# A change to a kernel

A Trainium2 kernel in raw Bass. Each change is traced through the code before it is run; then its result is given, and at the end why.

## The inputs

From the reference program:

~~~python
D_MODEL = 1024
BATCH = 1
SEQ = 2048
DEPTH = 1
DEC_BATCH = 8
DEC_SEQ = 4
PAST_LEN = 8192
PAGE_SIZE = 128
PLE_DIM = 256
EPS = 1e-6
A_HEADS = 4
A_DQK = 128
A_DV = 256
A_QK = A_HEADS * A_DQK
A_WIDTH = A_HEADS * A_DV
CONV_W = 4
CHUNK = 64
FORGET_BIAS = 3.0
B_HEADS = 8
B_KV = 2
B_HD = 128
B_WIDTH = B_HEADS * B_HD
IDX_HEADS = 8
IDX_DIM = 64
TOPK_MAX = 256
Q_BLOCK = 128
IN_SPLITS = (
    ('a_q', A_QK), ('a_k', A_QK), ('a_v', A_WIDTH), ('a_i', A_HEADS), ('a_f', A_HEADS),
    ('a_o', A_WIDTH), ('a_z', A_WIDTH),
    ('b_q', B_WIDTH), ('b_k', B_KV * B_HD), ('b_v', B_KV * B_HD), ('b_iq', IDX_HEADS * IDX_DIM),
    ('b_ik', IDX_DIM), ('b_iw', IDX_HEADS), ('b_z', B_WIDTH),
    ('g_a', D_MODEL), ('g_b', D_MODEL),
)
IN_COLS = sum(n for _, n in IN_SPLITS)
kernel_name = 'hybrid_mlstm_dsa_parallel_decode_step'
~~~

The reference program's inputs, by name, type and shape:

~~~text
x_prompt: float32 [1, 2048, 1024]
x_sample: float32 [8, 4, 1024]
cache_k: float32 [1, 640, 128, 2, 128]
cache_v: float32 [1, 640, 128, 2, 128]
cache_idx_k: float32 [1, 640, 128, 64]
page_table: int32 [8, 64]
state_C: float32 [1, 8, 4, 256, 128]
state_n: float32 [1, 8, 4, 128]
state_m: float32 [1, 8, 4]
state_conv: float32 [1, 8, 3, 1024]
p_prompt: float32 [1, 1, 2048, 256]
p_sample: float32 [1, 8, 4, 256]
w_in: float32 [1, 1024, 9296]
conv_w: float32 [1, 4, 1024]
conv_b: float32 [1, 1024]
if_bias: float32 [1, 8]
norm_a: float32 [1, 1024]
w_a_proj: float32 [1, 1024, 1024]
w_b_proj: float32 [1, 1024, 1024]
w_out: float32 [1, 1024, 1024]
norm_pre: float32 [1, 1024]
norm_post: float32 [1, 1024]
w_ple: float32 [1, 256, 1024]
w_ple_gate: float32 [1, 1024, 1024]
~~~

## The kernel

This version passes the check below. Parts that the changes do not touch are left out, as marked.

~~~python
import math
from contextlib import ExitStack
import concourse.bass as bass
from concourse import mybir
F32 = mybir.dt.float32
BF16 = mybir.dt.bfloat16
I32 = mybir.dt.int32
U32 = mybir.dt.uint32
ALU = mybir.AluOpType
ACT = mybir.ActivationFunctionType
AX_X = mybir.AxisListType.X
P = 128
D = 1024
KT = D // P
SEQ = 2048
NB = SEQ // P
DB, DT = 8, 4
SR = DB * DT
ROWS = SEQ + SR
NT = NB + 1
G = 5
GW = ROWS // G
# ... lines 23 to 31 left out
PLE = 256
# ... lines 33 to 39 left out
CH = 512
ROW_CHUNKS = [C_BK, C_AV, C_AV + CH]
ROW_UNITS = NT * len(ROW_CHUNKS)
TURN_PAIRS = [C_AO + 256 * n for n in range(4)] + [C_AZ + 256 * n for n in range(4)] + \
    [C_BZ + 256 * n for n in range(4)] + [C_GA + 256 * n for n in range(8)]
R_AV, R_BKV = 0, 2 * CH
# ... lines 46 to 66 left out
def load_norm_operands(sp, c, d, done):
    xt, gcol, sconv = norm_operands(c)
    for n in range(2):
        sp.dma_start(xt[n], prompt_tile(d, n)).then_inc(done, 16)
    sp.dma_start(gcol, d["norm_pre"].rearrange("a (t p) -> (a p) t", p=P)).then_inc(done, 16)
    sp.dma_start(sconv, d["state_conv"].rearrange("a b j c -> (a b j) c")).then_inc(done, 16)
def norm_phase(nc, c, d):
    with ExitStack() as ctx:
        sb = lambda name, shape, dt=F32: ctx.enter_context(nc.sbuf_tensor(name, shape, dt))
        sem = phase_semaphores(nc, ctx, "norm")
        xt, gcol, sconv = norm_operands(c)
        xs = [sb(f"xs{p}", [P, D]) for p in range(2)]
        junk = sb("junk", [P, D])
# ... lines 80 to 86 stand in the diff
        squared, rooted, rstd_ready, scaled = sem("squared"), sem("rooted"), sem("rstd_ready"), sem("scaled")
        transposed, evac_a, evac_v = sem("transposed"), sem("evac_a"), sem("evac_v")
        conv_t = sem("conv_t")
        halo = sem("halo")
        def pairs(eng, body):
            for p in range(2):
# ... lines 93 to 126 left out
        def _(act):
# ... lines 128 to 130 left out
                    act.wait_ge(x_loaded[p], 16 * j)
                    act.wait_ge(rstd_ready, n - 1)
                nc.scalar.activation(junk[0:rows, :], xt[p][0:rows, :], ACT.Square,
                                     accum_out=ss[0:rows, p:p + 1]).then_inc(squared, 1)
                act.wait_ge(squared, n + 1)
                nc.scalar.activation(rt[0:rows, p:p + 1], ss[0:rows, p:p + 1], ACT.Sqrt, scale=1.0 / D,
                                     bias=c["eps"][0:rows, 0:1]).then_inc(rooted, 1)
# ... lines 138 to 145 stand in the diff
        def _(dve):
            dve.wait_ge(conv_t, 1)
            nc.vector.tensor_copy(c["us"][:, :, :, 0:3],
                                  cps[:, :, :].rearrange("p t (b j) -> p t b j", j=3)).then_inc(halo, 1)
            def scale(j, p, rows, warm):
                n = 2 * j + p
                dve.wait_ge(rooted, n + 1)
                if warm:
                    dve.wait_ge(scaled, n - 1)
                nc.vector.reciprocal(rstd[0:rows, p:p + 1], rt[0:rows, p:p + 1]).then_inc(rstd_ready, 1)
                dve.wait_ge(rstd_ready, n + 1)
                if warm:
                    dve.wait_ge(transposed, n - 1)
                nc.vector.tensor_scalar(xs[p][0:rows, :], xt[p][0:rows, :], rstd[0:rows, p:p + 1], None,
                                        ALU.mult).then_inc(scaled, 1)
# ... lines 161 to 169 stand in the diff
            for t in range(KT):
                ins = nc.tensor.transpose(cps[:, t, :], sconv[:, t * P:(t + 1) * P], c["ident"][0:24, 0:24])
            ins.then_inc(conv_t, 1)
            def tile(j, p, rows, warm):
# ... lines 174 to 183 stand in the diff
def transposed_projection_phase(nc, c, d):
    with ExitStack() as ctx:
        sb = lambda name, shape, dt=F32: ctx.enter_context(nc.sbuf_tensor(name, shape, dt))
        sem = phase_semaphores(nc, ctx, "transposed_projection")
        wt = c["wt"]
        u = [sb(f"u{p}", [P, 3 + ROWS]) for p in range(2)]
        acc = [c["kT"][:, p, :] for p in range(2)]
        sig = sb("sig", [P, ROWS])
# ... lines 192 to 198 left out
        gi = sb("gi", [4, ROWS])
        ki = sb("ki", [P, ROWS])
# ... lines 201 to 207 left out
        ab, bt, gg = mt, gf[:, 0:SEQ], lf[:, 0:SEQ]
        pg = ctx.enter_context(nc.psum_tensor("pg", [P, G, 512], F32))
        pt = ctx.enter_context(nc.psum_tensor("pt", [P, 3, 512], F32))
# ... lines 211 to 242 left out
        def _(sp):
            def load(j, p, col):
                sp.wait_ge(group_mm, G * (2 * j + p - 1))
                sp.dma_start(wt[p][:, :, :], w_in[:, :, bass.ds(col, P)]).then_inc(w_loaded[p], 16)
# ... lines 247 to 267 left out
            sp.dma_start(d["sg"][1], gi[:, SEQ:ROWS]).then_inc(sample_stored, 16)
            loads(6, 7, C_BQ + 4 * P)
            sp.wait_ge(gate_step, 3 + NB + 1)
            sp.dma_start(d["o_m_prompt"][0, 0].rearrange("(h a) -> h a", a=1), mt[:, SEQ - 1:SEQ]).then_inc(gate_stored, 16)
# ... lines 272 to 297 left out
        def _(pool):
# ... lines 299 to 309 left out
            def store(j, p, conv, warm):
# ... lines 311 to 314 left out
                else:
                    pool.wait_ge(group_out, G * (n + 1))
                    src = u[p][:, 0:ROWS]
# ... lines 318 to 323 left out
        def _(pe):
            def groups(w, bank_free, m, done):
                for g in range(G):
                    bank_free(g)
                    for k in range(KT):
                        ins = nc.tensor.matmul(pg[0:m, g, 0:GW], w[:, k, 0:m], c["xnT"][:, k, g * GW:(g + 1) * GW],
# ... lines 330 to 355 left out
            for x, src in enumerate((mt, gg)):
                for h in range(4):
                    ins = nc.tensor.matmul(pb[:, x, h, :], sel[:, h, :], src[0:4, P - 1:SEQ:P], start=True, stop=True)
# ... lines 359 to 362 left out
            for n in range(NT):
# ... lines 364 to 371 left out
        def _(act):
            act.wait_ge(consts, 16 * 6)
            act.wait_ge(halo0, 2)
            def tile(j, p, conv, warm):
                n = 2 * j + p
                for g in range(G):
                    act.wait_ge(group_mm, G * n + g + 1)
                    if conv:
                        if g == 0 and warm:
                            act.wait_ge(conv_step, STEPS * (n - 1))
                        nc.scalar.copy(u[p][:, 3 + g * GW:3 + (g + 1) * GW], pg[:, g, 0:GW]).then_inc(group_out, 1)
                    else:
                        if g == 0:
                            act.wait_ge(stored[p], 16 * j)
                        nc.scalar.copy(u[p][:, g * GW:(g + 1) * GW], pg[:, g, 0:GW]).then_inc(group_out, 1)
# ... lines 387 to 393 left out
            for g in range(G):
                at = slice(g * GW, (g + 1) * GW)
                act.wait_ge(small_mm, g + 1)
                nc.scalar.copy(ki[0:SMALL_END, at], pg[0:SMALL_END, g, 0:GW]).then_inc(small_out, 1)
# ... lines 398 to 408 left out
            for h in range(2):
                nc.scalar.copy(rows35[:, h * 512:(h + 1) * 512], pt[0:35, h, :]).then_inc(raw_rows, 1)
# ... lines 411 to 416 left out
        def _(dve):
            dve.wait_ge(qs_set, 2)
            dve.wait_ge(consts, 16 * 6)
            def tile(j, p, conv, warm):
# ... lines 421 to 425 left out
                av = a[:, SEQ:ROWS].rearrange("p (b t) -> p b t", t=DT)
                nc.vector.tensor_copy(us[:, n, :, 3:7],
                                      raw[:, 3 + SEQ:3 + ROWS].rearrange("p (b t) -> p b t", t=DT)).then_inc(conv_step, 1)
                nc.vector.tensor_copy(last3[:, n, :], raw[:, SEQ:SEQ + 3]).then_inc(conv_step, 1)
                for k in range(4):
                    wk = cw[:, k, bass.ds(n, 1)]
                    dve.wait_ge(conv_step, STEPS * n + 2 * k + 2)
                    for o, i in ((a[:, 0:SEQ], raw[:, k:k + SEQ]), (av, us[:, n, :, k:k + DT])):
                        if k == 0:
                            ins = nc.vector.tensor_scalar(o, i, wk, cw[:, 4, bass.ds(n, 1)], ALU.mult, ALU.add)
# ... lines 436 to 439 left out
                nc.vector.scalar_tensor_tensor(a, a, qs[:, bass.ds(n, 1)], sig[:, :],
# ... lines 441 to 456 left out
            nc.vector.tensor_copy(lfs[:, :], lf[:, SEQ:ROWS]).then_inc(gate_step, 1)
            nc.vector.tensor_tensor_scan(mt[:, 0:SEQ], lf[:, 0:SEQ], gi[:, 0:SEQ], 0.0, ALU.add, ALU.max).then_inc(gate_step, 1)
# ... lines 459 to 462 left out
            nc.vector.tensor_tensor(gg, bt, mt[:, 0:SEQ], ALU.subtract).then_inc(gate_step, 1)
# ... lines 464 to 492 left out
RING = 4
def projection_events():
    events = [("row", n, m) for n in range(len(ROW_CHUNKS)) for m in range(NT)]
# ... lines 496 to 520 left out
def row_projection_and_topk_phase(nc, c, d):
    with ExitStack() as ctx:
# ... lines 523 to 526 left out
        score = [sb(f"score{p}", [P, SEQ]) for p in range(2)]
        mask = [sb(f"mask{p}", [P, SEQ], BF16) for p in range(2)]
# ... lines 529 to 546 left out
        st_av = kT_flat[:, 0:RING * CH].rearrange("p (n e) -> p n e", n=RING)
        pr = ctx.enter_context(nc.psum_tensor("pr", [P, 4, 512], F32))
        pi = ctx.enter_context(nc.psum_tensor("pi", [P, 2, 2, 512], F32))
# ... lines 550 to 552 left out
        row_mm, row_out = sem("row_mm"), sem("row_out")
        st_stored = [sem(f"st_stored{p}") for p in range(RING)]
# ... lines 555 to 563 left out
        number = {e: v for v, e in enumerate(events)}
        w_in = d["w_in"].rearrange("a (k p) n -> (a p) k n", p=P)
        ROW_AT = (R_BKV, R_AV, R_AV + CH)
        NPAIR = len(TURN_PAIRS)
        def evacuated(kind, n, m):
            return number[kind, n, m] + 1
# ... lines 570 to 576 stand in the diff
            def load_pair(pair):
                col = TURN_PAIRS[pair]
                sp.dma_start(wr[pair % 2][:, :, :], w_in[:, :, col:col + 2 * P]).then_inc(wr_loaded[pair % 2], 16)
            sp.dma_start(w1[:, :, :], w_in[:, :, C_AV:C_AV + CH]).then_inc(row_loaded[0], 16)
            for n in range(3):
                for m in range(NT):
                    unit = NT * n + m
                    rows, slot = tile_rows(m), unit % RING
# ... lines 585 to 590 stand in the diff
                            dst = d[f"o_{name}_sample"].rearrange("a b t k e -> (a b t) (k e)") if m == NB else \
                                d[f"o_{name}_prompt"].rearrange("a b (n q) k e -> (a b n) q (k e)", q=P)[m]
                            sp.dma_start(dst, src[:, lo:lo + 256]).then_inc(st_stored[slot], 16)
                if n == 0:
                    for slot in range(RING):
                        sp.wait_ge(st_stored[slot], stored_rows(slot, NT))
                    for x in range(2):
                        sp.dma_start(w0[x][:, :, :], w_in[:, 4 * x:4 * x + 4, C_AV + CH:C_AV + 2 * CH]).then_inc(row_loaded[1], 16)
                if n == 1:
                    sp.wait_ge(row_mm, 2 * NT)
# ... lines 601 to 603 left out
            for pair in range(NPAIR):
# ... lines 605 to 609 left out
                sp.wait_ge(row_out, evacuated("last", pair, 1))
# ... lines 611 to 618 left out
        def _(pe):
            piece = 0
            for kind, n, *step in schedule:
                if kind == "piece":
# ... lines 623 to 633 left out
                    continue
# ... lines 635 to 637 left out
                if v >= 4:
                    pe.wait_ge(row_out, v - 3)
                if kind == "row":
                    rows = tile_rows(m)
                    skip = 0 if n else KV * HD
                    if m == 0 and n:
                        pe.wait_ge(row_loaded[n - 1], 16 * n)
                    if n == 0:
                        for kv in range(KV):
                            nc.tensor.transpose(pr[0:rows, b, kv * HD:(kv + 1) * HD], kT[:, kv, m * P:m * P + rows],
# ... lines 648 to 653 stand in the diff
                    for k in range(KT):
                        ins = nc.tensor.matmul(pr[:, b, 0:GW], wr[n % 2][:, k, m * P:(m + 1) * P],
                                               c["xnT"][:, k, 4 * GW:5 * GW], start=k == 0, stop=k == KT - 1)
                else:
                    pair, gp = divmod(n, 2)
                    x, y = wr[pair % 2], sc4[pair % 2]
                    g0, g1 = (slice((2 * gp + e) * GW, (2 * gp + e + 1) * GW) for e in range(2))
# ... lines 661 to 667 left out
                    for k in range(4):
                        lo, hi = k, 4 + k
                        lhs, rhs = (
                            (x[:, lo, 0:P], c["xnT"][:, lo, g0]),
                            (y[:, 1, k, :], tc[0][gp][:, k, :]),
                            (x[:, hi, 0:P], c["xnT"][:, hi, g0]),
                            (y[:, 2, k, :], tc[1][gp][:, k, :]),
                            (y[:, 0, k, :], c["xnT"][:, lo, g1]),
                            (y[:, 3, k, :], c["xnT"][:, hi, g1]),
                            (x[:, hi, P:2 * P], tc[2][gp][:, k, :]))[m]
                        ins = nc.tensor.matmul(pr[:, b, 0:GW], lhs, rhs, start=k == 0, stop=k == 3)
                ins.then_inc(row_mm, 1)
        @block.scalar
        def _(act):
# ... lines 682 to 689 left out
            for kind, n, *step in schedule:
                if kind == "piece":
# ... lines 692 to 707 left out
                    continue
                m, = step
                act.wait_ge(row_mm, evacuated(kind, n, m))
                b = number[kind, n, m] % 4
                src = pr[:, b, 0:GW]
                if kind == "row":
                    rows, unit = tile_rows(m), NT * n + m
# ... lines 715 to 720 stand in the diff
                    if m == 0 and n:
                        act.wait_ge(last_stored, 16 * n)
                    if m == 0 and n == 0:
                        for slot in range(RING):
                            act.wait_ge(st_stored[slot], stored_rows(slot, ROW_UNITS))
                    nc.scalar.copy(last[:, m, :], src).then_inc(row_out, 1)
                else:
                    if m == 0:
                        if n >= 2:
                            act.wait_ge(turn_stored[n % 2], 16 * (n // 2))
                        else:
                            for slot in range(RING):
                                act.wait_ge(st_stored[slot], stored_rows(slot, ROW_UNITS))
# ... lines 734 to 739 left out
                    nc.scalar.copy(dst, src).then_inc(row_out, 1)
        @block.gpsimd
        def _(pool):
            def pair_sums(pair):
# ... lines 744 to 746 left out
                if pair < 2:
                    pool.wait_ge(row_mm, 2 * NT if pair == 0 else ROW_UNITS)
# ... lines 749 to 764 left out
            for kind, n, *step in schedule:
                if kind == "prod":
                    m, = step
                    o = out[n % 2]
                    if m:
                        pool.wait_ge(row_out, evacuated("prod", n, m))
                        sums = ((), ((1, o[:, 0, :]),), ((0, extra[0][:, :]),), ((2, o[:, 1, :]),),
                                ((1, o[:, 3, :]), (3, o[:, 2, :])), ((1, extra[1][:, :]),), ((2, extra[0][:, :]),))[m]
                        for e, (slot, term) in enumerate(sums):
# ... lines 774 to 776 left out
                            nc.gpsimd.tensor_tensor(o[:, slot, :], o[:, slot, :], term, ALU.add).then_inc(added, 1)
                    if m == 6 and n % 2 == 0 and n // 2 + 1 < NPAIR:
                        pair_sums(n // 2 + 1)
                    continue
                if kind == "row":
                    m, = step
                    if (n, m) == (2, NT - 1):
                        pair_sums(0)
                        pool.wait_ge(row_mm, ROW_UNITS)
                        for gp in range(2):
                            b11, b12 = [c["xnT"][:, 0:4, (2 * gp + e) * GW:(2 * gp + e + 1) * GW] for e in range(2)]
                            pool.wait_ge(t_step, 6)
                            nc.gpsimd.tensor_tensor(b12, b12, b11, ALU.subtract).then_inc(t1_ready, 1)
                    continue
                if kind == "last":
                    continue
# ... lines 793 to 825 left out
        def _(dve):
# ... lines 827 to 829 left out
            for gp in range(2):
                (b11, b12), (b21, b22) = [[c["xnT"][:, 4 * h:4 * h + 4, (2 * gp + e) * GW:(2 * gp + e + 1) * GW]
# ... lines 832 to 919 left out
def prompt_mixing_phase(nc, c, d, first, load_first, inputs, load_inputs, load_memory, early):
    with ExitStack() as ctx:
        sb = lambda name, shape, dt=F32: ctx.enter_context(nc.sbuf_tensor("mix_" + name, shape, dt))
        sem = phase_semaphores(nc, ctx, "prompt_mixing")
        ps = lambda name, shape: ctx.enter_context(nc.psum_tensor("mix_" + name, shape, F32))
        kT = sb("kT", [P, KV, SEQ])
# ... lines 926 to 953 left out
        mk = [sb(f"mk{p}", [P, SEQ], BF16) for p in range(2)]
        prob = [early[:, 0:SEQ], early[:, SEQ:2 * SEQ], sb("prob2", [P, SEQ])]
# ... lines 956 to 966 left out
        slot = ps("slot", [P, 2, 1024])
# ... lines 968 to 1004 left out
        def _(sp):
            def load_m(i):
# ... lines 1007 to 1010 left out
                for dst, src in ((aqk[p][:, :, :, :], d["qt"][0:8, :, rows].rearrange("(a t) p q -> p a t q", a=2)),
                                 (av[p][:, :, 0:DV], d["r"][rows, 0:D].rearrange("q (h e) -> q h e", h=AH)),
                                 (gb[p][:, :, :], d["g_scr"][0:1, :, rows].to_broadcast([P, AH, P]))):
# ... lines 1014 to 1033 left out
            sp.dma_start(sq, d["qt"][T_BQ:T_BK, :, SEQ:ROWS].rearrange("t p s -> p t s")).then_inc(s_loaded, 16)
            sp.dma_start(kTn, d["qt"][T_BK:T_IQ, :, SEQ:ROWS].rearrange("t p s -> p t s")).then_inc(s_loaded, 16)
            sp.dma_start(vn[0:SR, :], d["r"][SEQ:ROWS, R_BKV + 256:R_BKV + 512]).then_inc(s_loaded, 16)
# ... lines 1037 to 1051 left out
        def _(pool):
# ... lines 1053 to 1062 left out
            def mask_decay(i):
                p = i % 2
                pool.wait_ge(m_loaded[p], 48 * (i // 2 + 1))
                nc.gpsimd.tensor_tensor(gb[p][:, :, :], gb[p][:, :, :],
                                        c["future"][:, :].unsqueeze(1).to_broadcast([P, AH, P]), ALU.add).then_inc(gb_ready, 1)
            def gather(j):
# ... lines 1069 to 1073 left out
                for half in range(2):
                    pool.indirect_dma_start(out=kvg[j % KS][:, half, :], out_offset=None,
                                            in_=d[cache].rearrange("a n s k e -> (a n s) (k e)"),
                                            in_offset=bass.IndirectOffsetOnAxis(ap=c["rowid"][:, half, r:r + 1], axis=0)
# ... lines 1078 to 1084 left out
            for e in events:
# ... lines 1086 to 1101 left out
                if e == ("V", SR - 1):
                    pool.wait_ge(v_out, SR)
                    pool.dma_start(d["ybt"][:, :, SEQ:ROWS].rearrange("t p s -> p t s"), soT).then_inc(soT_stored, 16)
# ... lines 1105 to 1112 left out
        def _(pe):
# ... lines 1114 to 1125 left out
            for e in events:
                kind, i, p = e[0], e[1], e[1] % 2
                if kind == "S":
# ... lines 1129 to 1132 left out
                    for q, (lo, width) in enumerate(pieces((i + 1) * P)):
                        s = take_slot((*e, q))
                        for a, m in pieces(width, 512):
                            ins = mm(slot[:, s, a:a + m], bq[p][:, hd, :], kT[:, hd // 4, lo + a:lo + a + m], start=True, stop=True)
# ... lines 1137 to 1204 left out
                elif kind == "M1":
                    pe.wait_ge(m_loaded[p], 48 * (i // 2 + 1))
                    s = take_slot(e)
                    for hh in range(AH):
                        ins = mm(slot[:, s, hh * P:(hh + 1) * P], aqk[p][:, 1, hh, :], aqk[p][:, 0, hh, :], start=True, stop=True)
# ... lines 1210 to 1214 left out
                elif kind == "M2":
# ... lines 1216 to 1218 left out
                    for x in range(2):
                        s = take_slot((*e, x))
                        for y in range(2):
                            ins = mm(slot[:, s, 512 * y:512 * y + DV1], aqk[p][:, 0, 2 * x + y, :], cT[:, 2 * x + y, :],
                                     start=True, stop=True)
                        ins.then_inc(slot_mm, 1)
                elif kind == "M3":
                    after_slot(pe, ("M1", i))
                    for x in range(2):
                        s = take_slot((*e, x))
                        for y in range(2):
                            ins = mm(slot[:, s, 512 * y:512 * y + DV1], sd[:, 2 * x + y, :], av[p][:, 2 * x + y, :],
                                     start=True, stop=True)
                        ins.then_inc(slot_mm, 1)
                elif kind == "M4":
                    after_bank(pe, ("M1", i))
                    for x in range(2):
                        s = take_slot((*e, x))
                        for y in range(2):
                            ins = mm(slot[:, s, 512 * y:512 * y + DV1], kw[:, 2 * x + y, :], av[p][:, 2 * x + y, :],
# ... lines 1239 to 1243 left out
            for hh in range(AH):
                for x in range(2):
                    turn(slot[:, hh // 2, (hh % 2 * 2 + x) * P:(hh % 2 * 2 + x + 1) * P], cT[:, hh, x * P:(x + 1) * P], c["ident"][:, :])
            turn(pb[0:4, 0:P], cT[:, :, DV], c["ident"][:, :]).then_inc(last_t, 1)
        def copy_groups(act, i, hd):
            for q in range(key_groups(i)):
# ... lines 1250 to 1254 left out
                nc.scalar.copy(probT[:, t0:t1, hd % 4, :],
# ... lines 1256 to 1265 left out
        def _(act):
            act.wait_ge(par_loaded, 16)
            for e in events:
# ... lines 1269 to 1278 left out
                elif kind == "O":
# ... lines 1280 to 1284 left out
                    nc.scalar.copy(oT[n % 2][:, :, :], po[:, :].rearrange("p (g q) -> p g q", g=4)).then_inc(oT_ready, 1)
                elif kind == "K":
# ... lines 1287 to 1289 left out
                    nc.scalar.copy(skT[p], pb[:, :].rearrange("p (k s) -> p k s", k=KV)).then_inc(s_kT, 1)
# ... lines 1291 to 1295 left out
                elif kind == "V":
                    act.wait_ge(v_mm, i + 1)
                    nc.scalar.copy(soT[:, :, i], pb[:, p * BH:(p + 1) * BH]).then_inc(v_out, 1)
# ... lines 1299 to 1306 left out
                elif kind == "M2":
# ... lines 1308 to 1311 left out
                    for x in range(2):
                        s = slot_filled(act, (*e, x))
                        for y in range(2):
                            ins = nc.scalar.activation(inter[:, 2 * x + y, :], slot[:, s, 512 * y:512 * y + DV1], ACT.Copy,
# ... lines 1316 to 1328 left out
            for x in range(2):
                nc.scalar.copy(cout[:, 2 * x:2 * x + 2, :, :],
                               slot[:, x, 0:512].rearrange("p (h x e) -> p h x e", h=2, x=2)).then_inc(last_out, 1)
            nc.scalar.copy(dmat[0:4, 0, 0:P], pb[0:4, 0:P]).then_inc(last_out, 1)
        @block.vector
        def _(dve):
# ... lines 1335 to 1345 left out
            for e in events:
                kind, i, p = e[0], e[1], e[1] % 2
                if kind == "S":
                    hd = e[2]
                    b = (BH * i + hd) % AHEAD
                    for q, (lo, width) in enumerate(pieces((i + 1) * P)):
# ... lines 1352 to 1359 left out
                        nc.vector.tensor_tensor_reduce(out=prob[b][:, lo:lo + width], in0=slot[:, s, 0:width],
# ... lines 1361 to 1382 left out
                elif kind == "C":
                    dve.wait_ge(s_score, i + 1)
                    bank = pb[:, :].rearrange("p (k s) -> p k s", k=KV)
                    other = sx[:, :, 0:TOPK] if i else c["sbias"][:, 0:TOPK].unsqueeze(1).to_broadcast([P, KV, TOPK])
# ... lines 1387 to 1391 left out
                elif kind == "W" and i == 0:
                    dve.wait_ge(st.sem, st["new"])
                    nc.vector.tensor_tensor(sx[:, :, TOPK:TOPK + SR], pb[:, 0:KV * SR].rearrange("p (k s) -> p k s", k=KV),
                                            c["sbias"][:, TOPK:TOPK + SR].unsqueeze(1).to_broadcast([P, KV, SR]), ALU.add
# ... lines 1396 to 1416 left out
                elif kind == "M1":
# ... lines 1418 to 1421 left out
                    nc.vector.tensor_tensor(sd[:, :, :], slot[:, s, 0:512].rearrange("p (h q) -> p h q", h=AH),
                                            dmat[:, :, :], ALU.mult).then_inc(slot_free[s], 1)
                elif kind == "M3":
# ... lines 1425 to 1427 left out
                    for x in range(2):
                        s = slot_filled(dve, (*e, x))
                        after_slot(dve, ("M2", i, x))
                        nc.vector.tensor_tensor(h[:, 2 * x:2 * x + 2, :], inter[:, 2 * x:2 * x + 2, :],
                                                slot[:, s, :].rearrange("p (h e) -> p h e", h=2)[:, :, 0:DV1],
# ... lines 1433 to 1438 left out
                elif kind == "M4":
                    for x in range(2):
                        s = slot_filled(dve, (*e, x))
                        for y in range(2):
                            hh = 2 * x + y
                            ins = nc.vector.scalar_tensor_tensor(cT[:, hh, :], cT[:, hh, :], c["wp"][:, i, hh:hh + 1],
                                                                 slot[:, s, 512 * y:512 * y + DV1], ALU.mult, ALU.add)
# ... lines 1446 to 1469 left out
def gather_pages(pool, d, o, q):
    return pool.indirect_dma_start(out=o[f"pages{q % 2}"][:, :], out_offset=None,
                                   in_=d["cache_idx_k"].rearrange("a n s e -> (a n) (s e)"),
                                   in_offset=bass.IndirectOffsetOnAxis(ap=o["ptab"][:, q:q + 1].bitcast(U32), axis=0)
                                   ).then_inc(o["paged"][q % 2], 16)
def sample_index_projection_phase(nc, c, d, o):
    with ExitStack() as ctx:
# ... lines 1477 to 1485 left out
        x, xs, junk = (sb(n, [SR, D]) for n in ("x", "xs", "junk"))
        stat = sb("stat", [SR, 3])
        gcol = sb("gcol", [P, KT])
        xT = sb("xT", [P, KT, SR])
        w = sb("w", [P, KT, NC])
        px = ctx.enter_context(nc.psum_tensor("sp_px", [P, KT, SR], F32))
        pq = ctx.enter_context(nc.psum_tensor("sp_pq", [P, 5, SR], F32))
        pw = ctx.enter_context(nc.psum_tensor("sp_pw", [SR, IH], F32))
        pwc = ctx.enter_context(nc.psum_tensor("sp_pwc", [P, GATHERS], F32))
# ... lines 1495 to 1501 left out
        def _(sp):
# ... lines 1503 to 1506 left out
            sp.dma_start(gcol[:, :], d["norm_pre"].rearrange("a (t p) -> (a p) t", p=P)).then_inc(loaded, 16)
# ... lines 1508 to 1524 left out
        def _(act):
# ... lines 1526 to 1531 left out
            for e in range(2):
                nc.scalar.copy(iqd[64:128, :, 1, e:IH:2, :].rearrange("p b h t -> p h b t"),
                               pq[64 * e:64 * e + 64, 0:4, :].rearrange("p h (b t) -> p h b t", t=DT)).then_inc(operands, 1)
        @block.vector
        def _(dve):
# ... lines 1537 to 1540 left out
            nc.vector.tensor_scalar(xs[:, :], x[:, :], stat[:, 2:3], None, ALU.mult).then_inc(scaled, 1)
            dve.wait_ge(turned, 1)
            dve.wait_ge(loaded, 32)
            nc.vector.tensor_tensor(xT[:, :, :], px[:, :, :], gcol[:, :].unsqueeze(2).to_broadcast([P, KT, SR]), ALU.mult
# ... lines 1545 to 1564 left out
            for b in range(2):
                nc.vector.tensor_tensor(iwx[:, b, :, :, :], pw[:, :].unsqueeze(1).unsqueeze(3).to_broadcast([SR, 2, IH, DT]),
                                        member[:, DT * b:DT * b + DT].unsqueeze(1).unsqueeze(2).to_broadcast([SR, 2, IH, DT]),
# ... lines 1568 to 1575 left out
        def _(pe):
            pe.wait_ge(ident_step, 2)
            pe.wait_ge(scaled, 1)
            for k in range(KT):
                ins = nc.tensor.transpose(px[:, k, :], xs[:, k * P:(k + 1) * P], c["ident"][0:SR, 0:SR])
# ... lines 1581 to 1594 left out
def sample_index_phase(nc, c, d, o):
    with ExitStack() as ctx:
        sb = lambda name, shape, dt=F32: ctx.enter_context(nc.sbuf_tensor("si_" + name, shape, dt))
        sem = phase_semaphores(nc, ctx, "sample_index")
        ps = lambda name, shape: ctx.enter_context(nc.psum_tensor("si_" + name, shape, F32))
# ... lines 1600 to 1618 left out
        def copy_keys(eng, copy, half, n):
# ... lines 1620 to 1622 left out
            copy(keys[n % 2][:, 4 * half:4 * half + 4, :],
                 pt[:, half, :].rearrange("p (k s) -> p k s", k=4)).then_inc(keys_out[half], 1)
        def copy_scores(eng, copy, e, n):
# ... lines 1626 to 1630 left out
            copy(dst, p2[64 * e:64 * e + 64, n % 2, 0:256].rearrange("r (k p) -> r k p", k=8)).then_inc(score_out[e], 1)
# ... lines 1632 to 1713 left out
        def _(act):
            act.wait_ge(zeroed, 6)
            for q in range(GATHERS):
# ... lines 1717 to 1722 left out
                copy_keys(act, nc.scalar.copy, 0, NG * q)
                for g in range(NG):
# ... lines 1725 to 1730 left out
                    if g + 1 < NG:
                        copy_keys(act, nc.scalar.copy, 0, n + 1)
                    copy_scores(act, nc.scalar.copy, 0, n)
# ... lines 1734 to 1754 left out
def sample_selection(nc, c, d, sb, sem, bank):
# ... lines 1756 to 1783 left out
    def load(sp):
        sp.dma_start(score[:, 0:SEG_PAST], d["ss_scr"][:, :, 0:SEG_PAST].rearrange("s r k -> (s r) k")).then_inc(loaded, 16)
        sp.dma_start(score[3 * SR:P, SEG_PAST:SEG], d["ss_scr"][3, :, SEG_PAST:SEG]).then_inc(loaded, 16)
        for s in range(4):
            sp.dma_start(ptab[SR * s:SR * (s + 1), :],
                         d["page_table"][:, SEG_PAGES * s:SEG_PAGES * (s + 1)].unsqueeze(1).to_broadcast([DB, DT, SEG_PAGES])
# ... lines 1790 to 1811 left out
    def finish(dve):
# ... lines 1813 to 1817 left out
        for q in range(TOPK // ONE):
            cols = slice(ONE * q, ONE * q + ONE)
            link(nc.vector.tensor_tensor(one[:, :, :], pfl[:, 0, cols].unsqueeze(2).to_broadcast(shape),
                                         iota[:, :].unsqueeze(1).to_broadcast(shape), ALU.is_equal))
            link(nc.vector.tensor_tensor(one[:, :, :], one[:, :, :], ptf[:, :].unsqueeze(1).to_broadcast(shape), ALU.mult))
# ... lines 1823 to 1843 left out
        link(nc.vector.tensor_tensor(bnew, bm[:, :].unsqueeze(2).to_broadcast([SR, DB, DT]),
                                     seln[:, :].unsqueeze(1).to_broadcast([SR, DB, DT]), ALU.mult))
        link(nc.vector.tensor_scalar(bnew, bnew, -1.0, -NEG, ALU.add, ALU.mult))
        nc.vector.tensor_copy(expand[:, :, :], c["ident"][0:SR, 0:SR].unsqueeze(2).to_broadcast([SR, SR, 4])
# ... lines 1848 to 1861 left out
def sample_memory_inputs(nc, c, d, ctx):
# ... lines 1863 to 1872 left out
    def load(sp):
        sp.dma_start(qk[:, :, :, :], d["qt"][0:8, :, SEQ:ROWS].rearrange("(a t) p s -> p a t s", a=2)).then_inc(loaded, 16)
        sp.dma_start(vr[:, :, :].rearrange("p h e -> p (h e)"), d["r"][SEQ:ROWS, 0:D]).then_inc(loaded, 16)
        sp.dma_start(m0[:, :], d["state_m"][0].rearrange("b h -> h b")).then_inc(loaded, 16)
        sp.dma_start(n8[:, :, :].rearrange("p h e -> p (h e)"), d["state_n"][0].rearrange("b h e -> b (h e)")).then_inc(loaded, 16)
        for b in range(DB):
            rows = slice(DT * b, DT * b + DT)
            sp.dma_start(m0r[rows, :], d["state_m"][0, b:b + 1, :].to_broadcast([DT, AH])).then_inc(loaded, 16)
            sp.dma_start(nr[rows, :, :].rearrange("p h e -> p (h e)"),
                         d["state_n"][0, b:b + 1].rearrange("b h e -> b (h e)").to_broadcast([DT, AH * P])).then_inc(loaded, 16)
# ... lines 1883 to 1886 left out
def sample_memory_phase(nc, c, d, inputs, early):
    with ExitStack() as ctx:
        sb = lambda name, shape, dt=F32: ctx.enter_context(nc.sbuf_tensor("sm_" + name, shape, dt))
        sem = phase_semaphores(nc, ctx, "sample_memory")
        ps = lambda name, shape: ctx.enter_context(nc.psum_tensor("sm_" + name, shape, F32))
# ... lines 1892 to 1920 left out
        pr = ps("pr", [P, 512])
# ... lines 1922 to 1932 left out
        update_bank = (pa, pr)
        block = ctx.enter_context(nc.Block())
        @block.sync
        def _(sp):
# ... lines 1937 to 1953 left out
            sp.dma_start(d["y"][SEQ:ROWS, 0:D], ya[:, :, :].rearrange("p h e -> p (h e)")).then_inc(stored, 16)
# ... lines 1955 to 1975 left out
        def _(dve):
# ... lines 1977 to 1981 left out
            step(nc.vector.tensor_copy(last[:, :, :], id32[:, :, DT - 1:DT].to_broadcast([SR, DB, DT])), "last")
# ... lines 1983 to 1999 left out
            dve.wait_ge(t.sem, t["rows"])
# ... lines 2001 to 2009 left out
            step(nc.vector.tensor_tensor(wpx[:, :, :], wpr[:, :].unsqueeze(1).to_broadcast([SR, DB, AH]),
                                         last[:, :, 0:1].to_broadcast([SR, DB, AH]), ALU.mult), "wpx")
# ... lines 2012 to 2015 left out
            nc.vector.tensor_copy(wp8[:, :], pr[0:DB, 0:AH])
            step(nc.vector.tensor_copy(wpb[:, :, :], pr[:, 32:64].rearrange("p (b h) -> p b h", b=DB)), "wpb")
# ... lines 2018 to 2026 left out
            def decay(hh):
                dve.wait_ge(c_used, DB * (hh + 1))
                state = C[:, :, hh, :, :].rearrange("p b x e -> p b (x e)")
                step(nc.vector.tensor_tensor(state, state, wpb[:, :, hh:hh + 1].to_broadcast([P, DB, 2 * P]), ALU.mult),
# ... lines 2031 to 2052 left out
            step(nc.vector.tensor_tensor(n8[:, :, :], n8[:, :, :], wp8[:, :].unsqueeze(2).to_broadcast([DB, AH, P]), ALU.mult), "n0")
# ... lines 2054 to 2064 left out
        def _(act):
# ... lines 2066 to 2076 left out
            def rows():
# ... lines 2078 to 2082 left out
                step(nc.scalar.copy(kq[:, 1, :, :], pn[0:SR, 1, :].rearrange("p (h e) -> p h e", h=AH)), "q")
# ... lines 2084 to 2086 left out
            for n in range(AH * DB):
# ... lines 2088 to 2090 left out
                nc.scalar.copy(cT[n % 2][:, :, :], pc[n % 2][:, 0:2 * P].rearrange("p (x e) -> p x e", x=2)).then_inc(c_out, 1)
# ... lines 2092 to 2113 left out
        def _(pe):
# ... lines 2115 to 2118 left out
                ins.then_inc(t.sem, t.step("rows"))
# ... lines 2120 to 2138 left out
            def spread():
                pe.wait_ge(v.sem, v["wpx"])
                nc.tensor.matmul(pr[:, 32:64], ones[:, :], wpx[:, :, :].rearrange("p b h -> p (b h)"), start=True, stop=True)
                nc.tensor.matmul(pr[0:DB, 0:AH], last[:, :, 0], wpr[:, :], start=True, stop=True).then_inc(t.sem, t.step("wpb"))
# ... lines 2143 to 2202 left out
def merge_events():
    events = []
    for g in range(G):
        for m in range(KT):
            events.append(("unit", KT * 2 * g + m))
            if m in (1, 3, 5, 6):
                events.append(("turn", PIECES * g + (1, 3, 5, 6).index(m)))
        for m in range(KT):
            events.append(("unit", KT * (2 * g + 1) + m))
# ... lines 2212 to 2225 left out
        rows = [("E", q, 0)]
# ... lines 2227 to 2252 left out
def output_phase(nc, c, d, first, early):
    with ExitStack() as ctx:
# ... lines 2255 to 2294 left out
        xs, mts, npost_s, gsum = late(PLE), late(KT, SR), late(PLE), late(P)
        peTs, pe_s = mts[:, 0:2, :], xTs[0:SR, :, :].rearrange("p a b -> p (a b)")
        U = [ctx.enter_context(nc.psum_tensor(f"out_u{j}", [P, 2, 512], F32)) for j in range(4)]
# ... lines 2298 to 2332 left out
        def _(sp):
# ... lines 2334 to 2381 left out
            sp.dma_start(npost[:, :], d["norm_post"][0:1, :].to_broadcast([P, D])).then_inc(npost_loaded, 16)
# ... lines 2383 to 2391 left out
            sp.dma_start(mts, d["mt"][:, :, SEQ:ROWS].rearrange("k p s -> p k s")).then_inc(sample_loaded, 16)
            for c4 in range(4):
                strip, cols = slice(SR * c4, SR * c4 + SR), slice(PLE * c4, PLE * (c4 + 1))
                sp.dma_start(xs[strip, :], d["x_sample"].rearrange("b t c -> (b t) c")[:, cols]).then_inc(sample_loaded, 16)
                sp.dma_start(npost_s[strip, :], d["norm_post"][0:1, cols].to_broadcast([SR, PLE])).then_inc(sample_loaded, 16)
# ... lines 2397 to 2412 left out
        def _(pool):
# ... lines 2414 to 2431 left out
            for kind, e, *_ in events:
# ... lines 2433 to 2440 left out
                elif kind == "unit":
# ... lines 2442 to 2472 left out
            for c4 in range(4):
                pool.dma_start(d["y_sample"].rearrange("b t c -> (b t) c")[:, PLE * c4:PLE * (c4 + 1)],
                               xs[SR * c4:SR * c4 + SR, :]).then_inc(sample_stored, 16)
            store(PAIRS - 1)
        @block.tensor
        def _(pe):
            for kind, e, *_ in events:
# ... lines 2480 to 2488 left out
                elif kind == "unit":
# ... lines 2490 to 2514 left out
            def strips(v, lhs, w, wt):
                for k in range(KT):
                    for c4 in range(4):
                        cols = slice(PLE * (c4 % 2), PLE * (c4 % 2 + 1))
                        block = w[:, k, PLE * c4:PLE * (c4 + 1)] if c4 < 2 or k >= KT // 2 else wt[:, 0, k, cols]
                        ins = nc.tensor.matmul(bank(v)[SR * c4:SR * c4 + SR, 0:PLE], lhs(k), block,
                                               start=k == 0, stop=k == KT - 1 and c4 < 2)
                for k in range(KT // 2):
                    for c4 in (2, 3):
                        ins = nc.tensor.matmul(bank(v)[SR * c4:SR * c4 + SR, 0:PLE], lhs(k),
                                               w[:, k, PLE * (c4 - 2):PLE * (c4 - 1)], start=False, stop=k == KT // 2 - 1)
                return ins
            for v, (kind, q, j) in enumerate(entries):
# ... lines 2528 to 2587 left out
                elif kind == "sample_turn":
                    pe.wait_ge(sample_step, 3)
                    for k in range(2):
                        ins = nc.tensor.transpose(bank(v)[:, k * P:(k + 1) * P], xs[:, k * P:(k + 1) * P], c["ident"][:, :])
# ... lines 2592 to 2594 left out
                else:
                    wait_freed(pe, "sample_rows", 0, 0)
                    for k in range(2):
                        for c4 in range(4):
                            ins = nc.tensor.matmul(bank(v)[SR * c4:SR * c4 + SR, 0:PLE], peTs[:, k, :],
                                                   wp[:, k, PLE * c4:PLE * (c4 + 1)], start=k == 0, stop=k == 1)
                ins.then_inc(entry_mm, 1)
        @block.scalar
        def _(act):
# ... lines 2604 to 2654 left out
            for v, (kind, q, j) in enumerate(entries):
                src = bank(v)
                if evacuations((kind, q, j))[0] == "act":
                    act.wait_ge(entry_mm, v + 1)
                    if kind == "O":
# ... lines 2660 to 2664 left out
                        ins = nc.scalar.copy(out_rows[q][:, 0, 0:512], src)
                    elif kind == "G":
                        act.wait_ge(*((y_ready, 2 * q) if q else (x1_ready, 2)))
                        ins = nc.scalar.copy(gate_rows[:, 0, 0:512], src)
                    elif kind == "X":
                        i, h = divmod(j, 2)
                        ins = nc.scalar.copy(xT[:, 4 * h:4 * h + 4, i * P:(i + 1) * P], src.rearrange("p (k q) -> p k q", k=4))
# ... lines 2672 to 2698 left out
        def _(dve):
# ... lines 2700 to 2750 left out
            for c4 in (0, 1):
                nc.vector.tensor_copy(gsum[:, SR * c4:SR * c4 + SR], gsum[:, 2 * SR:3 * SR]).then_inc(sum_ready, 1)
# ... lines 2753 to 2772 left out
            for v, (kind, q, j) in enumerate(entries):
                src = bank(v)
                if evacuations((kind, q, j))[0] == "dve":
# ... lines 2776 to 2792 left out
                    else:
# ... lines 2794 to 2796 left out
                        nc.vector.tensor_tensor(xs, xs, os[:, :], ALU.add).then_inc(sample_step, 2)
# ... lines 2798 to 2805 left out
                if (kind, q, j) == ("G", 3, 5):
# ... lines 2807 to 2813 left out
                    nc.vector.tensor_tensor(xs, xs, os[:, :], ALU.add).then_inc(sample_step, 1)
# ... lines 2815 to 2830 left out
        top.enter_context(nc.allow_non_contiguous_dma(reason="a few small vectors are loaded by column"))
# ... lines 2832 to 2899 left out
~~~

## The check

Each version is built for the chip and then run in the instruction-level simulator with its race detector on. The run must end, and the outputs must be finite and agree with the reference within bounds. A version can fail by a data race, a semaphore race, a deadlock, NaN or inf, wrong values, a read of memory that it has not written, or a refusal by the build. The simulator fills memory that was never written with NaN and refuses most reads of bytes that still belong to an earlier tile.

## Change 1, to the kernel above

~~~diff
--- before.py
+++ after.py
@@ -80,7 +80,7 @@
         ss = sb("ss", [P, 2])
         rt = sb("rt", [P, 2])
         rstd = sb("rstd", [P, 2])
-        xps = [ctx.enter_context(nc.psum_tensor(f"xps{p}", [P, 2, 4, P], F32)) for p in range(2)]
+        xps = [ctx.enter_context(nc.psum_tensor(f"xps{p}", [P, 12, P], F32)) for p in range(2)]
         cps = ctx.enter_context(nc.psum_tensor("cps", [P, KT, 24], F32))
         x_loaded = [sem(f"x_loaded{p}") for p in range(2)]
         weights_loaded = sem("weights_loaded")
@@ -138,8 +138,8 @@
             def copies(j, p, rows):
                 n = 2 * j + p
                 act.wait_ge(transposed, n + 1)
-                for k in range(KT // 2):
-                    nc.scalar.activation(c["xnT"][:, k, bass.ds(n * P, rows)], xps[p][:, k // 4, k % 4, 0:rows],
+                for k in range(2):
+                    nc.scalar.activation(c["xnT"][:, k, bass.ds(n * P, rows)], xps[p][:, k + 2, 0:rows],
                                          ACT.Copy, scale=gcol[:, k:k + 1]).then_inc(evac_a, 1)
             staggered(act, statistics, copies)
         @block.vector
@@ -161,9 +161,9 @@
             def copies(j, p, rows):
                 n = 2 * j + p
                 dve.wait_ge(transposed, n + 1)
-                for k in range(KT // 2, KT):
-                    nc.vector.tensor_scalar(c["xnT"][:, k, bass.ds(n * P, rows)], xps[p][:, k // 4, k % 4, 0:rows],
-                                            gcol[:, k:k + 1], None, ALU.mult).then_inc(evac_v, 1)
+                nc.vector.tensor_tensor(c["xnT"][:, 2:KT, bass.ds(n * P, rows)], xps[p][:, 4:KT + 2, 0:rows],
+                                        gcol[:, 2:KT].unsqueeze(2).to_broadcast([P, KT - 2, rows]), ALU.mult
+                                        ).then_inc(evac_v, 1)
             staggered(dve, scale, copies)
         @block.tensor
         def _(pe):
@@ -174,10 +174,10 @@
                 n = 2 * j + p
                 pe.wait_ge(scaled, n + 1)
                 if warm:
-                    pe.wait_ge(evac_a, 4 * (n - 1))
-                    pe.wait_ge(evac_v, 4 * (n - 1))
+                    pe.wait_ge(evac_a, 2 * (n - 1))
+                    pe.wait_ge(evac_v, n - 1)
                 for k in range(KT):
-                    ins = nc.tensor.transpose(xps[p][:, k // 4, k % 4, 0:rows], xs[p][0:rows, k * P:(k + 1) * P],
+                    ins = nc.tensor.transpose(xps[p][:, k + 2, 0:rows], xs[p][0:rows, k * P:(k + 1) * P],
                                               c["ident"][0:rows, 0:rows])
                 ins.then_inc(transposed, 1)
             pairs(pe, tile)
@@ -570,7 +570,7 @@
         def pieces_before(t):
             return sum(IH // 2 * len(pieces((b + 1) * P, 512)) for b in blocks[:t])
         def stored_rows(slot, unit):
-            return sum(48 if u < NT else 16 for u in range(slot, unit, RING))
+            return sum(48 if u < NT else 64 if u % NT == NB else 16 for u in range(slot, unit, RING))
         block = ctx.enter_context(nc.Block())
         @block.sync
         def _(sp):
@@ -585,6 +585,11 @@
                     src = st_av[0:rows, slot, :] if n else st_kv[0:rows, slot, :]
                     sp.wait_ge(row_out, unit + 1)
                     at = slice(ROW_AT[n], ROW_AT[n] + CH)
+                    if n and m == NB:
+                        for c4 in range(4):
+                            sp.dma_start(d["r"][SEQ:ROWS, ROW_AT[n] + c4 * P:ROW_AT[n] + c4 * P + P],
+                                         st_av[SR * c4:SR * c4 + SR, slot, 0:P]).then_inc(st_stored[slot], 16)
+                        continue
                     sp.dma_start(d["r"][m * P:m * P + rows, at], src).then_inc(st_stored[slot], 16)
                     if n == 0:
                         for name, lo in (("k", 0), ("v", 256)):
@@ -648,6 +653,11 @@
                                                 c["ident"][:, :])
                     for k in range(KT):
                         w = (wv[:, k, :], w1[:, k, :], w0[k // 4][:, k % 4, :])[n]
+                        if n and m == NB:
+                            for c4 in range(4):
+                                ins = nc.tensor.matmul(pr[SR * c4:SR * c4 + SR, b, 0:P], c["xnT"][:, k, SEQ:ROWS],
+                                                       w[:, P * c4:P * c4 + P], start=k == 0, stop=k == KT - 1)
+                            continue
                         ins = nc.tensor.matmul(pr[0:rows, b, skip:CH], c["xnT"][:, k, m * P:m * P + rows], w,
                                                start=k == 0, stop=k == KT - 1)
                 elif kind == "last":
@@ -715,6 +725,9 @@
                     slot = unit % RING
                     if unit >= RING:
                         act.wait_ge(st_stored[slot], stored_rows(slot, unit))
+                    if n and m == NB:
+                        nc.scalar.copy(st_av[:, slot, 0:P], pr[:, b, 0:P]).then_inc(row_out, 1)
+                        continue
                     dst = st_av[0:rows, slot, :] if n else st_kv[0:rows, slot, :]
                     nc.scalar.copy(dst, pr[0:rows, b, :]).then_inc(row_out, 1)
                 elif kind == "last":
~~~

### Trace

1. The hunks, in order.
 - `xps` grows from [P,2,4,P] to [P,12,P] F32: 4096 to 6144 bytes per partition, for each of two tensors.
 - Scalar `copies` now handles k = 0, 1 from slots k+2, with two `evac_a` increments per tile.
 - Vector `copies` becomes one `tensor_tensor` over k = 2..7 from slots 4..9, with one `evac_v` increment per tile.
 - PE writes slot k+2 and waits `2 * (n - 1)` and `n - 1`.
 - `stored_rows` gives 64 to units with u % 17 == 16 outside n = 0.
 - Sync stores such a unit with four DMAs.
 - PE computes it as four 32-partition strips of 128 columns.
 - Scalar copies it as [128,128].

2. Does PSUM still hold the norm phase? Each `xps` takes exactly three 2 KiB banks, so the pair fills banks' worth 0-2 and 3-5. `cps` is 8*24*4 = 768 bytes, one more bank. Seven of eight are used. Could something persistent hold another two? `pg` ([P, G, 512], five banks) plus `pt` (three banks) fill all eight in the next phase, so nothing is held across phases. The space is there.

3. Which banks do the readers share? Slots 0-3 are the first bank of an `xps`, 4-7 the second, 8-11 the third. Scalar reads slots 2, 3 (first bank). Vector reads slots 4..9 (second and third). The Trainium skill's PSUM page says any two engines on one bank and quadrant collide, reads included; here the two engines never meet in a bank. PE at that time writes the other parity's three banks. A single Vector read across two banks is contiguous within the tensor, and the skill's errata page allows one instruction to read several PSUM banks.

4. Do the indices match? k = 0 goes to slot 2, k = 7 to slot 9. Scalar reads `xps[p][:, k + 2, 0:rows]` for k = 0, 1 with `gcol[:, k:k + 1]`. Vector's `4:KT + 2` is 4:10, six slots, against `c["xnT"][:, 2:KT, ...]` and `gcol[:, 2:KT]`, six each. Element k pairs with slot k+2 throughout. For the last tile, n = 16, rows = 32: PE writes columns 0:32 of each slot and both readers take 0:32. Slots 0, 1, 10, 11 are neither written nor read, so no NaN comes from them.

5. Is the new Vector operand legal? One input is PSUM, the other a broadcast SBUF column, the output SBUF fp32. Only one tensor input comes from PSUM. The sample projection has the same form with `px` and `gcol...to_broadcast`. `gcol` was read by Vector before at the same place; its load wait stands on an omitted line, and the change does not move the read ahead of `dve.wait_ge(transposed, n + 1)`.

6. Semaphore counts. At n = 2, PE waits `evac_a` >= 2 and `evac_v` >= 1: tile 0 gave 2 and 1. At n = 9, 16 and 8: tiles 0..7 gave exactly that. At n = 16, 30 and 15: tiles 0..14. Tile n-2 is thus fully read before its banks are rewritten. Any other consumer of these two semaphores would be on omitted lines; none is printed. `transposed` still gets one increment, on the eighth transpose, and PE completes in order.

7. Strip matmuls, n = 1 and 2, m = 16. `lhsT` is `c["xnT"][:, k, SEQ:ROWS]`, [128,32]; `rhs` is `w[:, P * c4:P * c4 + P]`, [128,128]; output is `pr[SR * c4:SR * c4 + SR, b, 0:P]`, [32,128]. Starts are 0, 32, 64, 96, the legal column tiles; `strips` in `output_phase` uses the same starts.
 Four groups are open in one bank: does one group's start destroy another's sum? The PSUM page confines the clear to bank times the quadrants written, and each group owns one quadrant. start at k = 0 and stop at k = 7 hold for each. The four are column tiles of one full-K row tile, so the different-row-tile collision does not arise.

8. Control flow in PE: the new `continue` is inside `for k`, so after k = 7 the code reaches `ins.then_inc(row_mm, 1)` with `ins` the c4 = 3 matmul. Does that cover c4 = 0..2? The TensorE page says tiled matmuls complete in program order, so a single increment on the last is sound. `row_mm` still rises by one per event. The bank's previous reader is covered by `pe.wait_ge(row_out, v - 3)`.

9. Scalar side: `st_av[:, slot, 0:P]` from `pr[:, b, 0:P]`, all 128 partitions, every one written by step 7. It still gives one `row_out`, after the `st_stored` wait. The `continue` leaves the schedule loop body, whose rest is only the old copy. The write now covers partitions 32..127 of the slot, which the full tile four units earlier also used; that tile's store is what the wait covers. `kT` readers in `kT_flat` are PE transposes of n = 0, finished in order before `row_mm` reaches unit 17 or later.

10. Sync side: `continue` skips the plain store and the n == 0 block, which does not apply. The destination columns `ROW_AT[n] + c4 * P` receive partitions 32*c4 onward, matching the strip's columns of `w`. Shapes are [32,128] on both sides; the union is rows SEQ:ROWS, 512 columns, each once. `sp.wait_ge(row_out, unit + 1)` precedes all four.

11. Store counts. Four DMAs add 64. The new units are 33 (slot 1) and 50 (slot 2); unit 16 stays 48 because `u < NT` is tested first, and it still does three DMAs.
 - Unit 33 waits slot 1 at 4*48 + 4*16 = 256 (units 1..13, then 17..29).
 - Unit 37 waits 256 + 64 = 320, all of unit 33's DMAs.
 - For slot 2, units 2..14 give 192, units 18..46 give 8*16 = 128, unit 50 gives 64: 384, which `stored_rows(slot, ROW_UNITS)` also yields.
 Could unit 33's increments meet an earlier wait? They are issued only after Scalar passed the 256 wait and copied unit 33, so no. The early use, `stored_rows(slot, NT)`, sees only units below 17 and is unchanged.

12. Does `xnT` change under the strips? Pool's in-place `b12` subtraction follows `pool.wait_ge(row_mm, ROW_UNITS)`, which includes unit 50. Even so, it touches groups 0..3 (columns below 1664), while the strips read 2048:2080.

13. Forecast: no fault found. The riskiest access is Scalar's full-height read of `pr[:, b, 0:P]` after a single increment, closed by `ins.then_inc(row_mm, 1)` on the last in-order strip; the riskiest count is closed by `64 if u % NT == NB`. Residual doubt sits in omitted lines that might name `evac_*` or `st_stored` with old numbers. The version is expected to pass.

Verdict before the run: it passes the check (chance of passing: 90 in 100).

### Result

The version passed the check. It also gave the right result on a Trainium2 chip.

## Why change 1 passed

A near version failed with a data race:

~~~text
PsumBankConflict: PSUM bank conflict (core 0): Activation READ(xps0) and the earlier DVE READ(xps0) both use PSUM bank 0, partitions 0-31, and nothing orders them: the earlier instruction is DVE instruction #126 and engine Activation is only synchronized with DVE instructions through #123.
Prior Instruction I-1782 : DVE TensorTensor wait:S[norm_transposed]>=1 out=[dt.float32@xnT_set+4160:[[16640, 128], [2080, 6], [1, 128]]] in=[dt.float32@xps0_set+256:[[1024, 128], [1, 768]], dt.float32@kT_set+3074:[[4160, 128], [1, 6], [0, 128]]] op=AluOpType.mult  update:S[norm_evac_v]++1
[cut]
~~~

From that version to this one:

~~~diff
--- before.py
+++ after.py
@@ -81,5 +81,5 @@
         rt = sb("rt", [P, 2])
         rstd = sb("rstd", [P, 2])
-        xps = [ctx.enter_context(nc.psum_tensor(f"xps{p}", [P, 2, 4, P], F32)) for p in range(2)]
+        xps = [ctx.enter_context(nc.psum_tensor(f"xps{p}", [P, 12, P], F32)) for p in range(2)]
         cps = ctx.enter_context(nc.psum_tensor("cps", [P, KT, 24], F32))
         x_loaded = [sem(f"x_loaded{p}") for p in range(2)]
@@ -140,5 +140,5 @@
                 act.wait_ge(transposed, n + 1)
                 for k in range(2):
-                    nc.scalar.activation(c["xnT"][:, k, bass.ds(n * P, rows)], xps[p][:, k // 4, k % 4, 0:rows],
+                    nc.scalar.activation(c["xnT"][:, k, bass.ds(n * P, rows)], xps[p][:, k + 2, 0:rows],
                                          ACT.Copy, scale=gcol[:, k:k + 1]).then_inc(evac_a, 1)
             staggered(act, statistics, copies)
@@ -162,6 +162,5 @@
                 n = 2 * j + p
                 dve.wait_ge(transposed, n + 1)
-                src = xps[p][:, :, :, :].rearrange("q a b r -> q (a b) r")
-                nc.vector.tensor_tensor(c["xnT"][:, 2:KT, bass.ds(n * P, rows)], src[:, 2:KT, 0:rows],
+                nc.vector.tensor_tensor(c["xnT"][:, 2:KT, bass.ds(n * P, rows)], xps[p][:, 4:KT + 2, 0:rows],
                                         gcol[:, 2:KT].unsqueeze(2).to_broadcast([P, KT - 2, rows]), ALU.mult
                                         ).then_inc(evac_v, 1)
@@ -179,5 +178,5 @@
                     pe.wait_ge(evac_v, n - 1)
                 for k in range(KT):
-                    ins = nc.tensor.transpose(xps[p][:, k // 4, k % 4, 0:rows], xs[p][0:rows, k * P:(k + 1) * P],
+                    ins = nc.tensor.transpose(xps[p][:, k + 2, 0:rows], xs[p][0:rows, k * P:(k + 1) * P],
                                               c["ident"][0:rows, 0:rows])
                 ins.then_inc(transposed, 1)
~~~

The easiest place to break was the norm phase, where Scalar and Vector both evacuate `xps[p]` after the same `transposed` wait, with nothing ordering one against the other. The rule comes from the message and the PSUM skill page: two engines on one bank and quadrant conflict, even when both only read and the columns are disjoint.

The near version kept `[P, 2, 4, P]`, two banks of four 128-column slots. Scalar read slots 0 and 1. Vector's `src[:, 2:KT, 0:rows]` started at slot 2, so its slots 2 and 3 lay in bank 0 as well. The message shows this: the Vector input is `xps0_set+256` with `[1, 768]`, six slots from slot 2, and the conflict is on PSUM bank 0.

This version makes `xps` `[P, 12, P]`, three whole banks, and shifts every slot by two. PE writes `xps[p][:, k + 2, 0:rows]`. Scalar reads slots 2 and 3, the last half of the first bank. Vector's `xps[p][:, 4:KT + 2, 0:rows]` reads slots 4 to 9, in the second and third banks only. The boundary between the engines is now a bank boundary. The version passed, on the chip too.

The trace in hindsight. The forecast was right. Step 3 decided it: it put Scalar's slots 2, 3 in the first bank and Vector's 4 to 9 in the other two, and cited the rule that reads collide too. Step 13 ranked the `pr` read as riskiest, though the near run shows the `xps` split was the fragile place; step 3 had closed it. Step 5 left the `gcol` load wait to an omitted line, and step 13 left possible old counts of `evac_*` and `st_stored` to omitted lines; the passing run settles both.

To carry over. When a change splits one PSUM tensor's evacuation between Scalar and Vector on the same quadrants with no wait between them, compute the bank of each engine's first and last slot and check that the split falls on a bank boundary, since two reads conflict as well.
